# Reordering the sample-state steps of the GLA heads and the accumulation order of the sample-output matmuls

A Trainium2 kernel in raw Bass, reviewed for correctness before it was run.

## The reference

~~~python
import jax, jax.numpy as jnp
from jax import lax
import numpy as np
D_MODEL = 1024
BATCH = 1
SEQ = 512
DEPTH = 2
DEC_BATCH = 8
DEC_SEQ = 16
PAST_LEN = 512
CHUNK = 64
QBLOCK = 128
N_A = DEPTH // 2
N_B = DEPTH - N_A
H_A = 4
DK_A = D_MODEL // 2 // H_A
DV_A = D_MODEL // H_A
KD_A = H_A * DK_A
VD_A = H_A * DV_A
GATE_RANK = 16
GATE_TAU = 16.0
IN_A = 2 * KD_A + 2 * VD_A + GATE_RANK
H_B = 8
NOPE = 128
ROPE = 64
V_B = D_MODEL // H_B
VD_B = H_B * V_B
Q_LORA = 384
KV_LORA = 256
IN_B = Q_LORA + VD_B
ROPE_BASE = 10000.0
EPS = 1e-6
kernel_name = "yoco_gla_mla_streaming_step"
def rmsnorm(x, g):
    xf = x.astype(jnp.float32)
    y = xf * lax.rsqrt(jnp.mean(xf * xf, axis=-1, keepdims=True) + EPS)
    return (y * g.astype(jnp.float32)).astype(x.dtype)
def rope(x, pos):
    half = ROPE // 2
    inv = jnp.power(ROPE_BASE, -jnp.arange(half, dtype=jnp.float32) / half)
    ang = pos.astype(jnp.float32)[:, None] * inv[None, :]
    shp = (1, pos.shape[0]) + (1,) * (x.ndim - 3) + (half,)
    cos = jnp.cos(ang).reshape(shp)
    sin = jnp.sin(ang).reshape(shp)
    xf = x.astype(jnp.float32)
    x1, x2 = xf[..., :half], xf[..., half:]
    return jnp.concatenate([x1 * cos - x2 * sin, x2 * cos + x1 * sin], axis=-1).astype(x.dtype)
def gla_chunk_step(S, blk):
    q, k, v, g = blk
    C = q.shape[2]
    b = jnp.cumsum(g, axis=2)
    b_last = b[:, :, -1:, :]
    qe = q * jnp.exp(b)
    scores = jnp.einsum('bhtk,bhsk->bhts', qe, k * jnp.exp(-b))
    causal = jnp.tril(jnp.ones((C, C), dtype=bool))
    scores = jnp.where(causal, scores, 0.0)
    o = jnp.einsum('bhts,bhsv->bhtv', scores, v) + jnp.einsum('bhtk,bhkv->bhtv', qe, S)
    S_new = jnp.exp(b_last[:, :, 0, :])[..., None] * S + jnp.einsum(
        'bhsk,bhsv->bhkv', k * jnp.exp(b_last - b), v)
    return S_new, o
def gla_core(q, k, v, g, S0):
    B, H, T, _ = q.shape
    c = min(CHUNK, T)
    n = T // c
    def split(a):
        return a.reshape(B, H, n, c, a.shape[-1]).transpose(2, 0, 1, 3, 4)
    S, o = lax.scan(gla_chunk_step, S0, (split(q), split(k), split(v), split(g)))
    o = o.transpose(1, 2, 0, 3, 4).reshape(B, H, T, v.shape[-1])
    return o, S
def gla_layer(x, S0, norm_pre, w_in, w_gate2, b_gate, head_norm, w_out, norm_post):
    B, T, _ = x.shape
    h = rmsnorm(x, norm_pre)
    proj = h @ w_in
    q, k, v, gate, glr = jnp.split(
        proj, [KD_A, 2 * KD_A, 2 * KD_A + VD_A, 2 * KD_A + 2 * VD_A], axis=-1)
    z = (glr @ w_gate2 + b_gate).astype(jnp.float32)
    g = jax.nn.log_sigmoid(z) / GATE_TAU
    def heads(a, d):
        return a.astype(jnp.float32).reshape(B, T, H_A, d).transpose(0, 2, 1, 3)
    o, S = gla_core(heads(q, DK_A) * (DK_A ** -0.5), heads(k, DK_A), heads(v, DV_A),
                    heads(g, DK_A), S0.astype(jnp.float32))
    o = rmsnorm(o.transpose(0, 2, 1, 3), head_norm.reshape(H_A, DV_A)).reshape(B, T, VD_A)
    o = o.astype(x.dtype) * jax.nn.silu(gate)
    return x + rmsnorm(o @ w_out, norm_post), S
def shared_kv(x, pos, kv_norm, kv_w_down, kv_latent_norm):
    h = rmsnorm(x, kv_norm)
    lat = h @ kv_w_down
    ckv = rmsnorm(lat[..., :KV_LORA], kv_latent_norm)
    krope = rope(lat[..., KV_LORA:], pos)
    return ckv, krope
def expand_kv(ckv, krope, w_uk, w_uv):
    B, S, _ = ckv.shape
    k_nope = (ckv @ w_uk).reshape(B, S, H_B, NOPE)
    k = jnp.concatenate(
        [k_nope, jnp.broadcast_to(krope[:, :, None, :], (B, S, H_B, ROPE)).astype(k_nope.dtype)], axis=-1)
    v = (ckv @ w_uv).reshape(B, S, H_B, V_B)
    return k, v
def mla_attend(q, k, v, q_offset):
    B, T, H, D = q.shape
    S = k.shape[1]
    blk = min(QBLOCK, T)
    n = T // blk
    scale = D ** -0.5
    k_chunk = jnp.arange(S) // CHUNK
    qb = q.reshape(B, n, blk, H, D).transpose(1, 0, 2, 3, 4)
    def one(args):
        qi, i = args
        q_chunk = (q_offset + i * blk + jnp.arange(blk)) // CHUNK
        s = jnp.einsum('bqhd,bshd->bhqs', qi, k).astype(jnp.float32) * scale
        s = jnp.where(k_chunk[None, :] <= q_chunk[:, None], s, -jnp.inf)
        p = jax.nn.softmax(s, axis=-1).astype(v.dtype)
        return jnp.einsum('bhqs,bshd->bqhd', p, v)
    o = lax.map(one, (qb, jnp.arange(n)))
    return o.transpose(1, 0, 2, 3, 4).reshape(B, T, H, v.shape[-1])
def mla_layer(x, k, v, pos, q_offset, norm_pre, w_in, q_norm, w_uq, w_out, norm_post):
    B, T, _ = x.shape
    h = rmsnorm(x, norm_pre)
    proj = h @ w_in
    q_lat, gate = proj[..., :Q_LORA], proj[..., Q_LORA:]
    q = (rmsnorm(q_lat, q_norm) @ w_uq).reshape(B, T, H_B, NOPE + ROPE)
    q = jnp.concatenate([q[..., :NOPE], rope(q[..., NOPE:], pos)], axis=-1)
    o = mla_attend(q, k, v, q_offset).reshape(B, T, VD_B) * jax.nn.silu(gate)
    return x + rmsnorm(o @ w_out, norm_post)
def trunk(x, gla_state0, cache_ckv, cache_krope, pos_offset,
          a_norm_pre, a_w_in, a_w_gate2, a_b_gate, a_head_norm, a_w_out, a_norm_post,
          kv_norm, kv_w_down, kv_latent_norm, kv_w_uk, kv_w_uv,
          b_norm_pre, b_w_in, b_q_norm, b_w_uq, b_w_out, b_norm_post):
    T = x.shape[1]
    pos = pos_offset + jnp.arange(T)
    states = []
    ckv_new = krope_new = k_sh = v_sh = None
    for layer in range(DEPTH):
        if layer == N_A:
            ckv_new, krope_new = shared_kv(x, pos, kv_norm, kv_w_down, kv_latent_norm)
            if cache_ckv is None:
                ckv_all, krope_all = ckv_new, krope_new
            else:
                ckv_all = jnp.concatenate([cache_ckv.astype(ckv_new.dtype), ckv_new], axis=1)
                krope_all = jnp.concatenate([cache_krope.astype(krope_new.dtype), krope_new], axis=1)
            k_sh, v_sh = expand_kv(ckv_all, krope_all, kv_w_uk, kv_w_uv)
        if layer < N_A:
            x, S = gla_layer(x, gla_state0[layer], a_norm_pre[layer], a_w_in[layer], a_w_gate2[layer],
                             a_b_gate[layer], a_head_norm[layer], a_w_out[layer], a_norm_post[layer])
            states.append(S)
        else:
            j = layer - N_A
            x = mla_layer(x, k_sh, v_sh, pos, pos_offset, b_norm_pre[j], b_w_in[j], b_q_norm[j],
                          b_w_uq[j], b_w_out[j], b_norm_post[j])
    return x, jnp.stack(states), ckv_new, krope_new
def setup_inputs(seed: int = 0) -> dict:
    key = jax.random.key(seed)
    ks = jax.random.split(key, 24)
    f32 = jnp.float32
    def w(k, shape, fan_in):
        return jax.random.normal(k, shape, f32) * (fan_in ** -0.5)
    def g(k, shape):
        return 1.0 + 0.05 * jax.random.normal(k, shape, f32)
    return {
        "x_prompt": jax.random.normal(ks[0], (BATCH, SEQ, D_MODEL), f32),
        "x_sample": jax.random.normal(ks[1], (DEC_BATCH, DEC_SEQ, D_MODEL), f32),
        "state_gla": jax.random.normal(ks[2], (N_A, DEC_BATCH, H_A, DK_A, DV_A), f32),
        "cache_ckv": jax.random.normal(ks[3], (DEC_BATCH, PAST_LEN, KV_LORA), f32),
        "cache_krope": jax.random.normal(ks[4], (DEC_BATCH, PAST_LEN, ROPE), f32),
        "a_norm_pre": g(ks[5], (N_A, D_MODEL)),
        "a_w_in": w(ks[6], (N_A, D_MODEL, IN_A), D_MODEL),
        "a_w_gate2": w(ks[7], (N_A, GATE_RANK, KD_A), GATE_RANK),
        "a_b_gate": 0.1 * jax.random.normal(ks[8], (N_A, KD_A), f32),
        "a_head_norm": g(ks[9], (N_A, VD_A)),
        "a_w_out": w(ks[10], (N_A, VD_A, D_MODEL), VD_A),
        "a_norm_post": g(ks[11], (N_A, D_MODEL)),
        "kv_norm": g(ks[12], (D_MODEL,)),
        "kv_w_down": w(ks[13], (D_MODEL, KV_LORA + ROPE), D_MODEL),
        "kv_latent_norm": g(ks[14], (KV_LORA,)),
        "kv_w_uk": w(ks[15], (KV_LORA, H_B * NOPE), KV_LORA),
        "kv_w_uv": w(ks[16], (KV_LORA, VD_B), KV_LORA),
        "b_norm_pre": g(ks[17], (N_B, D_MODEL)),
        "b_w_in": w(ks[18], (N_B, D_MODEL, IN_B), D_MODEL),
        "b_q_norm": g(ks[19], (N_B, Q_LORA)),
        "b_w_uq": w(ks[20], (N_B, Q_LORA, H_B * (NOPE + ROPE)), Q_LORA),
        "b_w_out": w(ks[21], (N_B, VD_B, D_MODEL), VD_B),
        "b_norm_post": g(ks[22], (N_B, D_MODEL)),
    }
def reference(x_prompt, x_sample, state_gla, cache_ckv, cache_krope,
              a_norm_pre, a_w_in, a_w_gate2, a_b_gate, a_head_norm, a_w_out, a_norm_post,
              kv_norm, kv_w_down, kv_latent_norm, kv_w_uk, kv_w_uv,
              b_norm_pre, b_w_in, b_q_norm, b_w_uq, b_w_out, b_norm_post):
    weights = (a_norm_pre, a_w_in, a_w_gate2, a_b_gate, a_head_norm, a_w_out, a_norm_post,
               kv_norm, kv_w_down, kv_latent_norm, kv_w_uk, kv_w_uv,
               b_norm_pre, b_w_in, b_q_norm, b_w_uq, b_w_out, b_norm_post)
    state0 = jnp.zeros((N_A, x_prompt.shape[0], H_A, DK_A, DV_A), jnp.float32)
    y_prompt, st_p, ckv_prompt, krope_prompt = trunk(x_prompt, state0, None, None, 0, *weights)
    past = cache_ckv.shape[1]
    y_sample, st_s, ckv_sample, krope_sample = trunk(x_sample, state_gla, cache_ckv, cache_krope,
                                                     past, *weights)
    state_gla_prompt = st_p.astype(x_prompt.dtype)
    state_gla_sample = st_s.astype(state_gla.dtype)
    return (y_prompt, y_sample, state_gla_prompt, state_gla_sample,
            ckv_prompt, krope_prompt, ckv_sample, krope_sample)
_drawn_inputs = setup_inputs
def setup_inputs(seed=0):
    import zlib
    import numpy as np
    out = dict(_drawn_inputs(seed))
    spreads = {}
    factors = {}
    for name, (base, spread) in spreads.items():
        noise = np.random.default_rng([zlib.crc32(name.encode()), seed]).standard_normal(out[name].shape)
        drawn = base * np.exp(spread * noise) if base else spread * noise
        out[name] = __import__('jax').numpy.asarray(drawn.astype(out[name].dtype))
    for name, factor in factors.items():
        out[name] = (out[name] * factor).astype(out[name].dtype)
    return out
~~~

## The kernel before

This version failed with a data race:

~~~text
RaceCondition: Single-core race (core 0)
WRITE(st_s_96) without proper synchronization with prior op READ(st_s_96) which is PE instruction #513, but this WRITE is only synchronized with PE instructions through #505.
Prior Instruction I-4360 :  PE Matmult out=[dt.float32@bank2_set:[[1024, 128], [1, 256]]] in=[dt.float32@st_s_96_set:[[2048, 128], [1, 256]], dt.float32@q_own_98_set:[[1024, 128], [1, 128]]] start_tensor_calc=False stop_tensor_calc=False tile_size=(128, 128) tile_position=(0, 0) 
Current Instruction I-2324 : DVE TensorTensor wait:S[state_in]>=16 out=[dt.float32@st_s_96_set:[[2048, 128], [1, 1024]]] in=[dt.float32@bank0_set:[[1024, 128], [1, 1024]], dt.float32@st_s_96_set:[[2048, 128], [1, 1024]]] op=AluOpType.add  update:S[vector_own]++1
~~~

Parts that the change does not touch are left out, as marked.

~~~python
import concourse.bass as bass
from concourse import mybir
from contextlib import ExitStack
P = 128
D = 1024
KD = D // P
SEQ = 512
SB, SL = 8, 16
PAST = 512
NP = SEQ // P
NT = NP + 1
TOK = NT * P
HALF = TOK // 2
HA, DK, DV = 4, 128, 256
RANK = 16
HB, NOPE, ROPE, VB = 8, 128, 64, 128
RH = ROPE // 2
QL, KL = 384, 256
KQ, KC = QL // P, KL // P
EPS = 1e-6
NEG = -float(2 ** 120)
SCALE = (NOPE + ROPE) ** -0.5
PIECE = 1024
NSTAGE = 3
NBANK = 4
# ... lines 26 to 31 left out
CONST, NCONST = columns((("ident", P), ("mask_p", P), ("mask_s", P), ("member", SB), ("cos", NT * RH), ("sin", NT * RH)))
CONST_R, NCONST_R = columns((("cum_p", P + 2), ("cum_s", P + 2), ("early", P), ("late", P), ("ones", P), ("others", 2 * P)))
# ... lines 34 to 60 left out
SLABS = slabs()
SLAB_NO = {name: n for n, name in enumerate(SLABS)}
PIECES = [(name, j) for name, pieces in SLABS.items() for j in range(len(pieces))]
PIECE_NO = {p: n for n, p in enumerate(PIECES)}
SLAB_NAMES = list(SLABS)
def stage_counts():
    count, out = [0] * NSTAGE, []
    for n, (name, j) in enumerate(PIECES):
        for w, k0, k1, *_ in SLABS[name][j]:
            count[n % NSTAGE] += 16 * (k1 - k0 if w == "uq_rope" else 1)
        out.append(count[n % NSTAGE])
    return out
STAGE_COUNT = stage_counts()
def steps():
    out = []
    def load(name):
        out.extend(("piece", name, j) for j in range(len(SLABS[name])))
    out += [("xn", 0), ("xn", 1)]
    load("glr")
    load(("v", 0))
    for t in range(NT):
        out += [("xT", "A", t)]
        if t + 2 < NT:
            out += [("xn", t + 2)]
        if t in (1, 3):
            out += [("vt", t // 2)]
    out += [("glr",), ("const",)]
    load(("qk", 0))
    for t in range(NT):
        out += [("z", t)]
    out += [("ln",), ("vt", 2), ("vt", 3), ("vt", 4)]
    for t in range(NT):
        out += [("lg", t), ("c", t)]
    out += [("lds", 0)]
    for h in range(HA):
        last = h + 1 == HA
        out += [("e", h), ("q", h), ("k", h), ("qlo", h), ("klo", h)]
        load(("g", h))
        if h:
            out += [("v", h)]
        out += [("kT", h)]
        if h:
            out += [("vs", h)]
        else:
            out += [("gt", h)]
        out += [("sc", h)]
        load(("wo", "A", 0) if last else ("qk", h + 1))
        if last:
            out += [("sclo", h), ("U", h), ("Us", h, 0), ("Us", h, 1), ("Slo", h), ("stp", h), ("sts", h), ("os", h), ("o", h), ("ldr",)]
            for t in range(NT):
                out += [("gl", t)]
                if t:
                    out += [("oT", t - 1)]
            load(("wo", "A", 1))
            out += [("oT", NT - 1)]
        else:
            if h:
                out += [("gt", h)]
            out += [("gts", h), ("sclo", h), ("U", h), ("Us", h, 0), ("Us", h, 1), ("Slo", h)]
            load(("v", h + 1))
            out += [("stp", h), ("os", h), ("o", h), ("sts", h), ("lds", h + 1)]
    project_out(out, load, "A")
    latent_layer(out, load)
    project_out(out, load, "B")
    return out
def project_out(out, load, ph):
    for s in range(3):
        out += [("y", ph, s), ("ys", ph, s)]
        if s < 2:
            load(("wo", ph, s + 2))
    if ph == "A":
        load("kvc")
    for t in range(NT + 3):
        if t < NT:
            out += [("yt", ph, t)]
            if ph == "A" and t == NT - 1:
                load("ql0")
        if ph == "A" and 0 <= t - 2 < NT:
            out += [("xT", "B", t - 2)]
        if ph == "A" and 0 <= t - 1 < NT:
            out += [("rx", t - 1)]
        if t < NT:
            out += [("r", ph, t), ("keep", t) if ph == "A" else ("oy", t)]
        if ph == "A" and 0 <= t - 3 < NT:
            out += [("lc", t - 3)]
def latent_layer(out, load):
    out += [("lcn",)]
    load("kq")
    out += [("qa",), ("qas",)]
    load(("gb", 3))
    out += [("kq",), ("kqs",), ("cn",), ("och",), ("qs",)]
    load(("gb", 2))
    out += [("gb", 3, 0), ("cT", 0), ("cT", 1), ("gb", 3, 1), ("cT", 2), ("cT", 3), ("cT", 4)]
    load("uqr")
    out += [("gb", 2, 0)] + [("qT", t) for t in range(NT)] + [("gb", 2, 1)]
    load(("gb", 1))
    out += [("qr", 0), ("gb", 1, 0), ("qr", 1), ("qrT", 0), ("qr", 2), ("qrT", 1), ("qr", 3), ("qrT", 2), ("qr", 4), ("gb", 1, 1)]
    load(("pre", 0))
    out += [("qrT", 3), ("qns", 0), ("wt", 0)]
    load(("pre", 1))
    load(("gb", 0))
    out += [("qrT", 4), ("qabs", 0), ("qns", 1), ("wt", 1)]
    load(("pre", 2))
    out += [("gb", 0, 0), ("qabs", 1), ("qns", 2), ("wt", 2), ("ldc", 0), ("ldc", 1), ("gb", 0, 1)]
    load(("pre", 3))
    load(("hd", 0))
# ... lines 167 to 169 left out
    for h in range(HB):
# ... lines 171 to 192 left out
        if more:
            out += [("sv", h)]
    out += [("cx", SB - 1), ("ldk",)]
    load(("wo", "B", 0))
    out += [("so",), ("soh",)]
    load(("wo", "B", 1))
PARTS = {
    "const": ("act",), "piece": ("sp", "pool", "act", "dve"), "lds": ("sp",), "sts": ("sp",), "stp": ("sp",), "ldr": ("sp",),
    "och": ("sp",), "ldc": ("sp",), "oy": ("sp",), "keep": ("sp",), "ldk": ("sp",), "yt": ("pe", "act"), "qns": ("pe", "act", "dve"), "xn": ("act", "pool", "dve"), "xT": ("pe", "act", "dve"), "glr": ("pe", "act"),
    "z": ("pe", "dve", "act"), "ln": ("act",), "lg": ("dve",), "c": ("pe", "act"), "e": ("act",),
    "q": ("pe", "dve", "act"), "k": ("pe", "dve", "act"), "qlo": ("dve",), "klo": ("dve",),
    "v": ("pe", "act", "dve"), "vs": ("pe", "act", "dve"), "kT": ("pe", "act", "dve"), "sc": ("pe", "dve", "act"),
    "sclo": ("dve",), "gt": ("pe", "act", "dve"), "gts": ("pe", "act", "dve"), "U": ("pe", "dve", "act"),
    "Slo": ("dve",), "os": ("pe", "act", "pool", "dve"), "o": ("pe", "act", "pool", "dve"), "Us": ("pe", "dve"),
    "oT": ("pe", "act", "dve"), "y": ("pe", "act", "dve"), "ys": ("pe", "act", "dve"), "r": ("pool", "dve", "act"),
    "rx": ("pool", "dve"), "lc": ("pe", "act", "dve"), "lcn": ("pool", "dve"), "vt": ("pe", "act", "dve"), "gl": ("pe", "act", "dve"),
# ... lines 209 to 220 left out
LAST_READER = {k: [e for e in p if e in ("act", "dve")][-1] for k, p in PARTS.items() if "pe" in p}
LAST_READER.update({k: "dve" for k in ("q", "k", "sc", "U")})
LAST_READER["S"] = LAST_READER["ss"] = LAST_READER["z"] = "act"
STEPS = steps()
# ... lines 225 to 231 left out
AT = count_parts()
def read_out(step):
    return ("dve", "r", *step[1:]) if step[0] == "yt" else (LAST_READER[step[0]], *step)
BANKED = [s for s in STEPS if "pe" in PARTS[s[0]]]
BANK_NO = {s: n for n, s in enumerate(BANKED)}
USERS = {"glr": ("glr",), "kvc": ("lc", NT - 1), "ql0": ("qas",), "kq": ("kqs",), "uqr": ("qr", NT - 1), "uv": ("so",)}
for _h in range(HA):
    USERS["qk", _h] = ("k", _h)
    USERS["v", _h] = ("vs", _h) if _h else ("vt", NT - 1)
    USERS["g", _h] = ("gts", _h) if _h + 1 < HA else ("gl", NT - 1)
for _ph in "AB":
    for _s in range(4):
# ... lines 244 to 248 left out
STAT = {}
for _name, _n in [(("x", t), 1) for t in range(NT)] + [(("x1", t), 1) for t in range(NT)] \
        + [(("o", h), NT) for h in range(HA)] + [(("y", ph, t), 4) for ph in "AB" for t in range(NT)] \
        + [(("yr", ph, t), 1) for ph in "AB" for t in range(NT)] + [(("lat",), NT), (("qa",), NT), (("qb",), NT)] \
        + [(("S", h, u), 2) for h in range(HB) for u in range(2)] + [(("ss", b), 1) for b in range(SB)]:
    STAT[_name] = (sum(b - a for a, b in STAT.values()), sum(b - a for a, b in STAT.values()) + _n)
NSTAT = max(b for _, b in STAT.values())
UNITS = ((3, 0), (2, 1))
KEY_UNITS = ((0, 3), (1, 2))
def program(nc, dram, outs):
    fp32, fp32r = mybir.dt.float32, mybir.dt.float32r
    ALU, ACT, AX = mybir.AluOpType, mybir.ActivationFunctionType, mybir.AxisListType
    MUL, ADD, SUB = ALU.mult, ALU.add, ALU.subtract
    (y_prompt, y_sample, st_prompt, st_sample, ckv_prompt, krope_prompt, ckv_sample, krope_sample) = outs
    kept = nc.dram_tensor("kept_rows", (P, NT, D), fp32, kind="Internal").ap()
# ... lines 264 to 269 left out
    with ctx:
        def sem(name):
            return ctx.enter_context(nc.semaphore(name))
# ... lines 273 to 315 left out
        tmp, kt = sb("tmp", [P, TOK]), sb("kt", [P, TOK])
        vv = pair("vv", [P, NT, DV])
        v_s = sb("v_s", [P, DV])
        z_at = place[0]
        qT, kT = pair("qT", [P, TOK]), pair("kT", [P, TOK])
        kn = pair("kn", [P, NT, DK])
        scT = pair("scT", [P, TOK])
        st_in = sb("st_in", [P, NP, DV])
        st = pair("st", [P, NP, DV])
        st_s = sb("st_s", [P, SB, DV])
        k_own = sb("k_own", [P, SB, DK])
        q_own = sb("q_own", [P, SB, P])
        th = st_in[:, :, :].rearrange("p t n -> p (t n)")
        place[0] = z_at
# ... lines 330 to 340 left out
        cn_s = pair("cn_s", [P, KL])
        qab = pair("qab", [P, KC, SB, HB * SL])
        temp_at = place[0]
        ckvn = sb("ckvn", [P, NT, KL])
# ... lines 345 to 355 left out
        place[0] = qS_at
        qS = sb("qS", [P, HB, SEQ], fp32r)
        qS_s_at = place[0]
        qS_s = sb("qS_s", [P, SB, HB, SL], fp32r)
        place[0] = qS_s_at
        oS_s = sb("oS_s", [P, HB, P], fp32r)
# ... lines 362 to 366 left out
        place[0] = hat_at
        qN = pair("qN", [P, SEQ])
        kN = pair("kN", [P, SEQ])
        sT = pair("sT", [P, KC, PAST])
        cn = pair("cn", [P, PAST // P, KL])
# ... lines 372 to 391 left out
        pb = [ctx.enter_context(nc.psum_tensor(f"bank{i}", [P, 2, 512], fp32)) for i in range(NBANK)]
# ... lines 393 to 414 left out
        stage_in = [sem(f"stage{i}_in") for i in range(NSTAGE)]
        state_in, state_out, final_out, rest_in, post_in = sem("state_in"), sem("state_out"), sem("final_out"), sem("rest_in"), sem("post_in")
        cache_in = [sem(f"cache{i}_in") for i in range(2)]
        latent_out, y_out, kept_out = sem("latent_out"), sem("y_out"), sem("kept_out")
# ... lines 419 to 444 left out
        def _(sp):
# ... lines 446 to 477 left out
            for step in STEPS:
# ... lines 479 to 485 left out
                elif kind == "lds":
# ... lines 487 to 489 left out
                    else:
                        after(sp, "pe", "c", NT - 1)
                    sp.dma_start(st_s[:, :, :], dram["state_gla"][0, :, h].rearrange("b k v -> k b v")).then_inc(state_in, 16)
                elif kind == "sts":
                    h = step[1]
                    after(sp, "dve", "Us", h, 1)
                    sp.dma_start(st_sample[0, :, h].rearrange("b k v -> k b v"), st_s[:, :, :]).then_inc(state_out, 16)
                elif kind == "stp":
                    h = step[1]
# ... lines 499 to 541 left out
        def _(pool):
# ... lines 543 to 547 left out
            def rms(name, width, count, factor=1.0):
# ... lines 549 to 553 left out
                return pool.tensor_scalar(r, r, factor, None, MUL)
            pool.memset(q_own[:, :, :], 0.0).then_inc(own_set, 1)
            pool.memset(glrT[:, :], 1.0).then_inc(ones_set, 1)
            link(pool.memset(minus_half[:, :], -0.5))
# ... lines 558 to 794 left out
        def _(dve):
# ... lines 796 to 816 left out
            for step in STEPS:
# ... lines 818 to 832 left out
                elif kind in ("xT", "oT"):
                    t = step[-1]
                    c = slice(t * P, (t + 1) * P)
                    last = low(hat[1][:, :, c], row.rearrange("p (k n) -> p k n", n=P), hat[0][:, :, c])
                elif kind == "z":
# ... lines 838 to 844 left out
                elif kind == "q":
# ... lines 846 to 851 left out
                    link(dve.scalar_tensor_tensor(tmp[:, :].rearrange("p (a n) -> p a n", a=2), v, DK ** -0.5,
                                                  Ep[:, :].rearrange("p (a n) -> p a n", a=2), MUL, MUL))
                    for b in range(SB):
                        last = dve.tensor_copy(q_own[:, b, b * SL:(b + 1) * SL], tmp[:, SEQ + b * SL:SEQ + (b + 1) * SL])
                elif kind == "k":
                    last = tt(kt[:, :].rearrange("p (a n) -> p a n", a=2), bank[:, :, 0:HALF], Em[:, :].rearrange("p (a n) -> p a n", a=2), MUL)
# ... lines 858 to 863 left out
                elif kind == "sc":
                    tt(tmp[:, 0:SEQ].rearrange("p (t n) -> p t n", n=P), bank[:, 0, :].rearrange("p (t n) -> p t n", n=P),
                       times(cst("mask_p"), NP), MUL)
                    last = tt(tmp[:, SEQ:TOK], bank[:, 1, 0:P], cst("mask_s"), MUL)
                elif kind == "sclo":
                    after(dve, "act", "sc", step[1])
                    last = low(scT[1][:, :], tmp[:, :], scT[0][:, :])
                elif kind == "v":
                    last = low(vv[1][:, 0:NP, :], row.rearrange("p (t n) -> p t n", n=DV), vv[0][:, 0:NP, :])
                elif kind == "vt":
                    last = low(vv[1][:, step[1], :], bank[:, 0, 0:DV], vv[0][:, step[1], :])
                elif kind == "gl":
                    t = step[1]
# ... lines 877 to 880 left out
                elif kind == "vs":
                    last = low(vv[1][:, NP, :], v_s[:, :], vv[0][:, NP, :])
                elif kind == "kT":
                    low(kn[1][:, :, :], row[:, 0:TOK].rearrange("p (t n) -> p t n", n=DK), kn[0][:, :, :])
                    last = tt(k_own[:, :, :], times(bank[:, 1, 0:P], SB), over(cst("member"), DK), MUL)
                elif kind == "gt":
                    h = step[1]
                    last = dve.scalar_tensor_tensor(rows[:, 0:NP, h * DV:(h + 1) * DV], th.rearrange("p (t n) -> p t n", n=DV), 1.0,
                                                    row.rearrange("p (t n) -> p t n", n=DV), ADD, MUL)
                elif kind == "gts":
                    h = step[1]
                    last = dve.scalar_tensor_tensor(rows[:, NP, h * DV:(h + 1) * DV], th[:, 0:DV], 1.0, bank[:, 0, 0:DV], ADD, MUL)
                elif kind == "U":
                    if step[1]:
                        dve.wait_ge(final_out, 16 * step[1])
                    for t in range(NP):
# ... lines 897 to 904 left out
                        else:
                            last = dve.tensor_scalar(st_in[:, 0, :], u, e_end, None, MUL)
                elif kind == "Slo":
                    after(dve, "act", "U", step[1])
                    last = low(st[1][:, 1:, :], st_in[:, 1:, :], st[0][:, 1:, :])
                elif kind == "Us":
                    _, h, j = step
                    dve.wait_ge(state_in, 16 * (h + 1))
                    v = st_s[:, 4 * j:4 * j + 4, :]
                    link(tt(v, row.rearrange("p (b n) -> p b n", n=DV), v, ADD))
                    for b in range(4 * j, 4 * j + 4):
                        e = Ep[:, SEQ + b * SL + SL - 1:SEQ + (b + 1) * SL]
                        last = dve.tensor_scalar(st_s[:, b, :], st_s[:, b, :], e, None, MUL)
                elif kind in ("o", "os"):
                    h = step[1]
                    for i, t in enumerate(range(NP) if kind == "o" else [NP]):
# ... lines 921 to 924 left out
                elif kind in ("y", "ys"):
                    _, ph, s = step
                    t = slice(0, NP) if kind == "y" else slice(NP, NT)
                    m = NP if kind == "y" else 1
                    y = rows if ph == "A" else y_rows
# ... lines 930 to 953 left out
                elif kind == "cT":
                    t = step[1]
                    c = slice(t * P, (t + 1) * P)
                    low(cT[1][:, :, c], bank[:, 0, 0:KL].rearrange("p (k n) -> p k n", n=P), cT[0][:, :, c])
                    last = low(krL[:, c], bank[0:ROPE, 1, 0:P], krS[0:ROPE, c])
                elif kind in ("qa", "qas", "kq", "kqs"):
                    t = slice(NP, NT) if kind[-1] == "s" else slice(0, NP)
                    n = t.stop - t.start
                    v = row[:, 0:n * 256].rearrange("p (t n) -> p t n", n=256)
# ... lines 963 to 971 left out
                elif kind == "qT":
                    t = step[1]
                    c = slice(t * P, (t + 1) * P)
                    last = low(qlT[1][:, :, c], bank[:, 0, 0:QL].rearrange("p (k n) -> p k n", n=P), qlT[0][:, :, c])
                elif kind == "gb":
# ... lines 977 to 990 left out
                elif kind == "qrT":
                    t = step[1]
                    last = low(rotary_to(t, slice(ROPE, P)), rotary_from(row, t), rotary_to(t, slice(0, ROPE)))
                elif kind == "qn":
                    last = low(qN[1][:, :], bank[:, 0, :], qN[0][:, :])
# ... lines 996 to 1021 left out
                elif kind == "O":
                    v = gateT[:, step[1], 0:SEQ]
                    last = tt(v, bank[:, 0, :], v, MUL)
                elif kind == "Oh":
                    h = step[1]
                    last = low(oT_lo[:, h, 0:SEQ], gateT[:, h, 0:SEQ], qS[:, h, :])
                elif kind == "ct":
                    last = low(sT[1][:, :, :], bank[:, :, :], sT[0][:, :, :])
# ... lines 1030 to 1045 left out
                elif kind == "so":
                    v = gateT[:, :, SEQ:TOK]
                    last = tt(v, row.rearrange("p (h n) -> p h n", n=P), v, MUL)
                elif kind == "soh":
                    last = low(oT_lo[:, :, SEQ:TOK], gateT[:, :, SEQ:TOK], oS_s[:, :, :])
                last.then_inc(done["dve"], 1)
                dve.wait_ge(done["dve"], AT["dve"][step])
        @block.tensor
        def _(pe):
            def mm3(out, a, b, first, last):
                pe.matmul(out, a[0], b[0], start=first, stop=False)
                pe.matmul(out, a[0], b[1], start=False, stop=False)
                return pe.matmul(out, a[1], b[0], start=False, stop=last)
            def cut(pair_, *idx):
                return tuple(x[idx] for x in pair_)
            A_ = slice(None)
            def natural(row, name, tiles, cols, kts, src):
                w = [x[:, :].rearrange("p (j m) -> p j m", m=PIECE)[:, :, 0:4 * cols].rearrange("p j (k n) -> p j k n", n=cols) for x in weights(name)]
                for i, t in enumerate(tiles):
                    for k in range(kts):
                        last = mm3(row[:, i * 256:i * 256 + cols], cut(src, A_, k, slice(t * P, (t + 1) * P)) if src else outT(k, t),
                                   cut(w, A_, k // 4, k % 4), k == 0, k == kts - 1)
                return last
            def outT(k, t):
# ... lines 1070 to 1072 left out
            for step in STEPS:
# ... lines 1074 to 1085 left out
                elif kind == "glr":
# ... lines 1087 to 1089 left out
                    for a in range(2):
                        for k in range(KD):
                            last = mm3(bank[0:RANK, a, 0:HALF], cut(w, A_, k), cut(hat, A_, k, slice(a * HALF, (a + 1) * HALF)), k == 0, k == KD - 1)
                elif kind == "z":
                    t = step[1]
                    after(pe, "act", "glr")
                    pe.wait_ge(gate_in, 32)
                    last = pe.matmul(bank[:, 0, :], glrT[:, t * P:(t + 1) * P], gate_w[:, :], start=True, stop=True)
                elif kind == "c":
                    t = step[1]
# ... lines 1100 to 1102 left out
                    for h in range(HA):
                        o = bank[:, h // 2, (h % 2) * (P + 2):(h % 2 + 1) * (P + 2)]
                        pe.matmul(o, lg[0][:, t, h * DK:(h + 1) * DK], m, start=True, stop=False)
                        last = pe.matmul(o, lg[1][:, t, h * DK:(h + 1) * DK], m, start=False, stop=True)
                elif kind in ("q", "k"):
                    h = step[1]
# ... lines 1109 to 1111 left out
                    for a in range(2):
                        for k in range(KD):
                            last = mm3(bank[:, a, 0:HALF], cut(w, A_, k), cut(hat, A_, k, slice(a * HALF, (a + 1) * HALF)), k == 0, k == KD - 1)
                elif kind in ("vt", "gl"):
                    t = step[1]
                    name = ("v", 0) if kind == "vt" else ("g", HA - 1)
                    ready(name)
                    if kind == "vt":
                        after(pe, "dve", "xT", "A", t)
                    last = natural(row, name, [t], DV, KD, hat)
                elif kind in ("v", "vs", "gt", "gts"):
                    name = ("v" if kind[0] == "v" else "g", step[1])
                    ready(name)
                    last = natural(row, name, [NP] if kind[-1] == "s" else range(NP), DV, KD, hat)
                elif kind == "kT":
                    after(pe, "dve", "k", step[1])
                    for t in range(NT):
                        last = pe.transpose(row[:, t * P:(t + 1) * P], kt[:, t * P:(t + 1) * P], ident)
                elif kind == "sc":
                    h = step[1]
                    after(pe, "dve", "klo", h)
                    for t in range(NT):
                        c = slice(t * P, (t + 1) * P)
                        last = mm3(row[:, c], cut(kT, A_, c), cut(qT, A_, c), True, True)
                elif kind == "U":
                    after(pe, "dve", *(("v", step[1]) if step[1] else ("vt", NT - 1)))
                    after(pe, "dve", "kT", step[1])
                    for t in range(NP):
                        last = mm3(row[:, t * DV:(t + 1) * DV], cut(kn, A_, t), cut(vv, A_, t), True, True)
                elif kind == "Us":
                    _, h, j = step
                    after(pe, "act", *(("vs", h) if h else ("vt", NT - 1)))
                    for b in range(4):
                        last = pe.matmul(row[:, b * DV:(b + 1) * DV], k_own[:, 4 * j + b, :], v_s[:, :], start=True, stop=True)
                elif kind == "o":
                    h = step[1]
                    after(pe, "dve", "sclo", h)
                    after(pe, "dve", "Slo", h)
                    for t in range(NP):
                        c = slice(t * P, (t + 1) * P)
                        o = row[:, t * DV:(t + 1) * DV]
                        last = mm3(o, cut(scT, A_, c), cut(vv, A_, t), True, t == 0)
                        if t:
                            last = mm3(o, cut(qT, A_, c), cut(st, A_, t), False, True)
                elif kind == "os":
                    h = step[1]
                    after(pe, "dve", "sclo", h)
                    after(pe, "dve", *(("vs", h) if h else ("vt", NT - 1)))
                    pe.wait_ge(state_in, 16 * (h + 1))
                    c = slice(SEQ, TOK)
                    mm3(row[:, 0:DV], cut(scT, A_, c), cut(vv, A_, NP), True, False)
                    for b in range(SB):
                        last = pe.matmul(row[:, 0:DV], q_own[:, b, :], st_s[:, b, :], start=False, stop=b == SB - 1)
                elif kind in ("y", "ys"):
                    _, ph, s = step
                    ready(("wo", ph, s))
                    after(pe, "dve", *(("oT", NP - 1 if kind == "y" else NP) if ph == "A" else ("Oh", HB - 1) if kind == "y" else ("soh",)))
                    last = natural(row, ("wo", ph, s), range(NP) if kind == "y" else [NP], 256, KD, hat if ph == "A" else None)
                elif kind == "yt":
                    _, ph, t = step
                    ready(("wo", ph, 3))
                    last = natural(row, ("wo", ph, 3), [t], 256, KD, hat if ph == "A" else None)
                elif kind == "lc":
                    ready("kvc")
                    after(pe, "dve", "xT", "B", step[1])
                    last = natural(row, "kvc", [step[1]], KL, KD, hat)
                elif kind == "cT":
                    t = step[1]
                    after(pe, "dve", "kqs")
                    for c in range(KC):
                        pe.transpose(bank[:, 0, c * P:(c + 1) * P], ckvn[:, t, c * P:(c + 1) * P], ident)
                    last = pe.transpose(bank[0:ROPE, 1, 0:P], krn[:, t, :], ident)
                elif kind in ("qa", "qas"):
                    ready("ql0")
                    last = natural(row, "ql0", range(NP) if kind == "qa" else [NP], 256, KD, hat)
                elif kind in ("kq", "kqs"):
                    ready("kq")
                    last = natural(row, "kq", [NP] if kind == "kqs" else range(NP), ROPE + QL - 256, KD, hat)
                elif kind == "qT":
                    t = step[1]
                    after(pe, "dve", "qs")
                    for k in range(KQ):
                        last = pe.transpose(bank[:, 0, k * P:(k + 1) * P], qln[:, t, k * P:(k + 1) * P], ident)
                elif kind == "gb":
                    _, s, j = step
                    ready(("gb", s))
                    w = [x[:, :].rearrange("p (k n) -> p k n", n=256) for x in weights(("gb", s))]
                    for a in range(2):
                        for k in range(KD):
                            last = mm3(bank[:, a, 0:HALF], cut(w, A_, k, slice(j * P, (j + 1) * P)), cut(hat, A_, k, slice(a * HALF, (a + 1) * HALF)), k == 0, k == KD - 1)
                elif kind == "qr":
                    t = step[1]
                    ready("uqr")
                    after(pe, "dve", "qT", NT - 1)
                    for g in range(2):
                        w = [x[:, g * PIECE:g * PIECE + KQ * 256].rearrange("p (k n) -> p k n", n=256) for x in weights("uqr")]
                        for k in range(KQ):
                            last = mm3(bank[:, 0, g * 256:(g + 1) * 256], cut(qlT, A_, k, slice(t * P, (t + 1) * P)), cut(w, A_, k), k == 0, k == KQ - 1)
                elif kind == "qrT":
                    t = step[1]
# ... lines 1212 to 1214 left out
                elif kind == "qn":
# ... lines 1216 to 1218 left out
                    for k in range(KQ):
                        last = mm3(bank[:, 0, :], cut(w, A_, k), cut(qlT, A_, k, slice(0, SEQ)), k == 0, k == KQ - 1)
                elif kind == "qns":
                    ready(("pre", step[1]))
                    for i in range(2):
                        w = [x[:, i * PIECE:i * PIECE + KQ * NOPE].rearrange("p (k n) -> p k n", n=NOPE) for x in weights(("pre", step[1]))]
                        for k in range(KQ):
                            last = mm3(bank[:, 0, i * P:(i + 1) * P], cut(w, A_, k), cut(qlT, A_, k, slice(SEQ, TOK)), k == 0, k == KQ - 1)
                elif kind == "wt":
                    for j, x in enumerate(weights(("pre", step[1]))):
# ... lines 1229 to 1232 left out
                elif kind == "kh":
                    h = step[1]
                    w = [x[:, KQ * NOPE:(KQ + KC) * NOPE].rearrange("p (k n) -> p k n", n=P) for x in weights(("hd", h))]
                    for c in range(KC):
                        last = mm3(bank[:, 0, :], cut(w, A_, c), cut(cT, A_, c, slice(0, SEQ)), c == 0, c == KC - 1)
                elif kind == "vh":
                    w = [cut(weights(("hd", 2 * step[1] + c)), A_, slice((KQ + KC) * NOPE, (KQ + KC) * NOPE + 2 * VB)) for c in range(KC)]
                    ready(("hd", 2 * step[1] + 1))
                    for t in range(NP):
                        for c in range(KC):
                            last = mm3(row[:, t * 2 * VB:(t + 1) * 2 * VB], cut(cT, A_, c, slice(t * P, (t + 1) * P)), w[c], c == 0, c == KC - 1)
                elif kind == "qabs":
                    after(pe, "act", "wt", step[1])
                    after(pe, "dve", "qns", step[1])
                    for i in range(2):
                        for c in range(KC):
                            j = (i * KC + c) * P
                            last = mm3(bank[:, 0, j:j + P], cut(wT, A_, slice(j, j + P)), cut(qN_s, A_, slice(i * P, (i + 1) * P)), True, True)
                elif kind == "S":
                    _, h, u = step
# ... lines 1253 to 1255 left out
                    for j, i in enumerate(UNITS[u]):
                        q, keys = slice(i * P, (i + 1) * P), slice(0, (i + 1) * P)
                        o = bank[:, j, keys]
                        mm3(o, cut(qN, A_, q), cut(kN, A_, keys), True, False)
                        pe.matmul(o, qS[:, h, q], krS[:, keys], start=False, stop=False)
                        pe.matmul(o, qS[0:ROPE, h, q], krL[:, keys], start=False, stop=False)
                        last = pe.matmul(bank[:, j, q], cst_r("early", 1), cst_r("late", 1), start=False, stop=True)
                elif kind == "T":
                    _, h, u = step
# ... lines 1265 to 1269 left out
                elif kind == "O":
# ... lines 1271 to 1273 left out
                    for s, u, at in ((s, u, n * (NP - KEY_UNITS[u][0]) * P) for u in range(2) for n, s in enumerate(KEY_UNITS[u])):
                        last = mm3(bank[:, 0, s * P:SEQ], cut(vN, A_, s, slice((h % 2) * VB, (h % 2 + 1) * VB)),
                                   cut(pT[u], A_, slice(at, at + (NP - s) * P)), s == 0, (u, s) == (1, KEY_UNITS[1][-1]))
                elif kind == "ct":
                    b = step[1]
# ... lines 1279 to 1286 left out
                elif kind == "ss":
# ... lines 1288 to 1290 left out
                    for o, keys, kr, kl in ((bank[:, 0, :], sT, skS[:, :], skL[:, :]),
                                            (bank[:, 1, 0:P], cut(cT, A_, A_, slice(SEQ, TOK)), krS[:, SEQ:TOK], krL[:, SEQ:TOK])):
                        for c in range(KC):
                            mm3(o, cut(qab, A_, c, b), cut(keys, A_, c), c == 0, False)
                        q = qS_s[:, b, :, :].rearrange("p h n -> p (h n)")
                        pe.matmul(o, q, kr, start=False, stop=False)
                        last = pe.matmul(o, q[0:ROPE, :], kl, start=False, stop=keys is sT)
                    a, _b = CONST_R["others"]
                    at = a + P - b * SL
                    last = pe.matmul(bank[:, 1, 0:P], cst_r("ones", 1), const_r[0:1, at:at + P], start=False, stop=True)
                elif kind == "st":
                    b = step[1]
# ... lines 1303 to 1305 left out
                elif kind == "sv":
# ... lines 1307 to 1310 left out
                    for s in range(NT):
                        last = mm3(bank[:, 0, 0:KL], cut(spT, A_, slice(s * P, (s + 1) * P)), cut(cn, A_, s) if s < NT - 1 else cut(cn_s, A_, A_), s == 0, s == NT - 1)
                elif kind == "cx":
                    after(pe, "dve", "sv", step[1])
                    for c in range(KC):
                        last = pe.transpose(bank[:, 0, c * P:(c + 1) * P], ctxn[:, c * P:(c + 1) * P], ident)
                elif kind == "so":
                    ready("uv")
                    after(pe, "dve", "cx", SB - 1)
                    w = [x[:, :].rearrange("p (k n) -> p k n", n=HB * VB) for x in weights("uv")]
                    for h in range(HB):
                        for c in range(KC):
                            ctx_h = [x[:, c, :, h * SL:(h + 1) * SL] for x in qab]
                            last = mm3(row[:, h * P:(h + 1) * P].rearrange("p (b n) -> p b n", n=SL), cut(w, A_, c, slice(h * VB, (h + 1) * VB)), ctx_h, c == 0, c == KC - 1)
                last.then_inc(done["pe"], 1)
_INS = ["x_prompt", "x_sample", "state_gla", "cache_ckv", "cache_krope", "a_norm_pre", "a_w_in", "a_w_gate2", "a_b_gate",
        "a_head_norm", "a_w_out", "a_norm_post", "kv_norm", "kv_w_down", "kv_latent_norm", "kv_w_uk", "kv_w_uv",
        "b_norm_pre", "b_w_in", "b_q_norm", "b_w_uq", "b_w_out", "b_norm_post"]
_GAINS = ["a_norm_pre", "a_head_norm", "kv_norm", "b_norm_pre", "b_q_norm"]
_OUTS = [(1, SEQ, D), (SB, SL, D), (1, 1, HA, DK, DV), (1, SB, HA, DK, DV), (1, SEQ, KL), (1, SEQ, ROPE), (SB, SL, KL), (SB, SL, ROPE)]
def constants():
# ... lines 1332 to 1341 left out
    cum_s[:, :P] = before * same * tau
    pos = np.concatenate([np.arange(SEQ), PAST + np.arange(P) % SL]).astype(np.float32)
    inv = np.power(np.float32(10000.0), -np.arange(RH, dtype=np.float32) / np.float32(RH)).astype(np.float32)
    ang = (pos[:, None] * inv[None, :]).reshape(NT, P, RH).transpose(1, 0, 2).reshape(P, NT * RH)
    row = np.ones((P, 1), np.float32)
    others = np.full(2 * P, NEG, np.float32)
    others[P:P + SL] = 0.0
    const = [np.eye(P), before, before * same, (i[:, None] // SL == np.arange(SB)[None, :]), np.cos(ang), np.sin(ang)]
    const_r = [cum_p, cum_s, row * (1 - half.T * 0 - (i >= P // 2)[None, :]), row * np.where(i >= P // 2, NEG, 0.0)[None, :], row * np.ones((1, P)), row * others[None, :]]
    return [np.ascontiguousarray(np.concatenate(x, axis=1).astype(np.float32)) for x in (const, const_r)]
def kernel(**inputs):
# ... lines 1353 to 1355 left out
    from concourse.bass_utils import run_bass_kernel_spmd as _run
    nc = _bacc.Bacc("TRN2", target_bir_lowering=False, num_devices=1)
    arrays, dram = {}, {}
    data = {name: _np.ascontiguousarray(inputs[name]) for name in _INS}
# ... lines 1360 to 1362 left out
    for name, a in data.items():
        arrays[f"in_{name}_dram"] = a
        dram[name] = nc.dram_tensor(f"in_{name}_dram", a.shape, _mybir.dt.from_np(a.dtype), kind="ExternalInput").ap()
    outs = [nc.dram_tensor(f"out_{i}_dram", shape, _mybir.dt.float32, kind="ExternalOutput").ap() for i, shape in enumerate(_OUTS)]
# ... lines 1367 to 1370 left out
~~~

## The change

The sample output of each GLA head needs the incoming state, while the state update changes `st_s` in place. The change schedules `os` ahead of both `Us` steps and `sts`, and moves `Slo` and `stp` forward with it. The update then follows the last read of the old state on the tensor queue. Inside `os` the eight state matmuls now open the PSUM group and the intra-chunk product closes it, so the state part need not wait for `sclo`.

~~~diff
--- before.py
+++ after.py
@@ -105,9 +105,9 @@
             out += [("gt", h)]
         out += [("sc", h)]
         load(("wo", "A", 0) if last else ("qk", h + 1))
         if last:
-            out += [("sclo", h), ("U", h), ("Us", h, 0), ("Us", h, 1), ("Slo", h), ("stp", h), ("sts", h), ("os", h), ("o", h), ("ldr",)]
+            out += [("sclo", h), ("U", h), ("Slo", h), ("stp", h), ("os", h), ("Us", h, 0), ("Us", h, 1), ("sts", h), ("o", h), ("ldr",)]
             for t in range(NT):
                 out += [("gl", t)]
                 if t:
                     out += [("oT", t - 1)]
@@ -115,11 +115,11 @@
             out += [("oT", NT - 1)]
         else:
             if h:
                 out += [("gt", h)]
-            out += [("gts", h), ("sclo", h), ("U", h), ("Us", h, 0), ("Us", h, 1), ("Slo", h)]
+            out += [("gts", h), ("sclo", h), ("U", h), ("Slo", h), ("stp", h), ("os", h), ("Us", h, 0), ("Us", h, 1), ("sts", h)]
             load(("v", h + 1))
-            out += [("stp", h), ("os", h), ("o", h), ("sts", h), ("lds", h + 1)]
+            out += [("o", h), ("lds", h + 1)]
     project_out(out, load, "A")
     latent_layer(out, load)
     project_out(out, load, "B")
     return out
@@ -1154,15 +1154,14 @@
                         if t:
                             last = mm3(o, cut(qT, A_, c), cut(st, A_, t), False, True)
                 elif kind == "os":
                     h = step[1]
+                    pe.wait_ge(state_in, 16 * (h + 1))
+                    for b in range(SB):
+                        pe.matmul(row[:, 0:DV], q_own[:, b, :], st_s[:, b, :], start=b == 0, stop=False)
                     after(pe, "dve", "sclo", h)
                     after(pe, "dve", *(("vs", h) if h else ("vt", NT - 1)))
-                    pe.wait_ge(state_in, 16 * (h + 1))
-                    c = slice(SEQ, TOK)
-                    mm3(row[:, 0:DV], cut(scT, A_, c), cut(vv, A_, NP), True, False)
-                    for b in range(SB):
-                        last = pe.matmul(row[:, 0:DV], q_own[:, b, :], st_s[:, b, :], start=False, stop=b == SB - 1)
+                    last = mm3(row[:, 0:DV], cut(scT, A_, slice(SEQ, TOK)), cut(vv, A_, NP), False, True)
                 elif kind in ("y", "ys"):
                     _, ph, s = step
                     ready(("wo", ph, s))
                     after(pe, "dve", *(("oT", NP - 1 if kind == "y" else NP) if ph == "A" else ("Oh", HB - 1) if kind == "y" else ("soh",)))
~~~

## The check

The check is the build for the chip, then a run in the instruction-level simulator with its race detector on. The run must end, and the outputs must be finite and agree with the reference within bounds. The ways it can end:

A. it passes
B. a data race: two accesses to the same memory (SBUF, PSUM or DRAM) that nothing orders, a PSUM bank conflict among them
C. a semaphore race: a wait that different increments can meet, or an increment or clear that is not ordered with a wait and can change what the wait sees
D. deadlock or hang: instructions wait on each other for ever, whether the build finds the cycle, the simulator stops, or the run times out
E. NaN or inf turns up in an output or on the way
F. wrong values: finite, but they differ from the reference by more than the check allows
G. a read of memory that was never written or still holds another tile's data, or an access out of bounds
H. the build refuses the kernel: no space, an operand or instruction that the hardware rules do not allow, or a check of the builder such as low-precision accumulation
I. the chip stops the program with an error

## The review, before the run

**The reported race on `st_s`.** The reference multiplies `qe` by the old state, so `os` must read `st_s` before `Us` overwrites it.
- The old PE order was `U`, `Us 0`, `Us 1`, `os`. Counting PE instructions for head 0 gives 501 through `U`, so `Us 0` ends at #505 and the first `q_own` matmul is #513. These are the numbers in the message.
- The new PE order is `U`, `os`, `Us 0`, `Us 1`. The DVE update waits for its own PE step, as the "through #505" wording shows, and that count now includes all of `os`. The Trainium skill's TensorE page says matmuls complete in program order. This race is closed for every head.

**`st_s` across heads.**
- `sts` waits `after(sp, "dve", "Us", h, 1)`. The hidden branch of `lds` very likely waits on `state_out`.
- `lds(h+1)` therefore follows `sts(h)`, DVE `Us(h,1)`, PE `Us(h,1)` and PE `os(h)`.
- `state_in` rises by 16 per head, and both waiters use `16 * (h + 1)`. The next increment cannot arrive before either wait has passed.

**`q_own` read earlier.** The state matmuls now precede `after(pe, "dve", "sclo", h)`. PE `U` of the same head has already waited on DVE `kT`, which follows DVE `q`, the writer of `q_own`. The next write, in `q(h+1)`, follows PE `q(h+1)` and so follows `os(h)`. Safe.

**PSUM group.** `start=b == 0` opens columns 0:256 of one bank. Seven matmuls accumulate, then `mm3(..., False, True)` adds three more and stops. All have 128 output rows and the same columns. By the Trainium skill's PSUM page, the first matmul clears the bits and the rest add. The terms are the same; only the rounding order changes.

**Bank rotation.** With four banks the order is `sc`, `gts`, `U`, `os`, `Us 0`, `Us 1`, `o` for h = 0.
- `Us 0` reuses the bank of `sc`, `Us 1` that of `gts`, and `o` that of `U`.
- `q(1)` reuses the bank of `os`.
- Each releasing reader comes earlier in `STEPS`. `BANK_NO` and `AT` are rebuilt from the list.

**Deadlock.** Every visible wait names an earlier step, or an earlier part of the same step. SP now issues `sts` before its part of the `v` `piece` steps. DVE reaches `Us` before it consumes those pieces, so SP is delayed but not blocked. `final_out` and `state_out` still gain 16 per head.

**`k_own` and `v_s`.** They are rewritten by DVE `kT(h+1)` and ACT `vs(h+1)`. Both wait for PE steps after `Us(h,1)`. Safe.

**`st_in`, `th` and `st`.** PE `o` still waits on DVE `Slo`, which follows `U`. `stp` only moves earlier on SP. Safe as far as shown.

**Least trust: `Ep`.** DVE `Us` reads `Ep` for its decay, and ACT `e(h+1)` rewrites `Ep`; `e` has no PE part.
- In the old order `Slo` followed `Us` on DVE. ACT `o(h)` waited on PE `o(h)`, which waited on `Slo(h)`, so `e(h+1)` was ordered after `Us(h,1)` for free.
- Now `Slo` precedes `Us`, and PE `o` waits only for `sclo`, `Slo` and the bank of `U`. None of these covers `Us`.
- `q(h+1)` would wait for `os(h)`, and `v(h+1)` for `Us(h,1)`, but both come too late for `e`.
- Safety now needs an explicit wait in the omitted ACT branch, such as one on `("Us", h - 1, 1)`. The author does write redundant data waits: PE `o` waits for both `sclo` and `Slo`. `e` is a step whose overwrite hazard has to be considered by itself, so such a wait is likely but not visible.
- Without it the detector would report ACT writing `Ep` against the DVE read at head 1.

**Later phases.** SP is ordered after `Us` through `sts`, and PE `y` waits on DVE `oT`. Regions reused after the last head therefore stay ordered. Shapes, dtypes and allocations are unchanged.

Chances: A 66%, B 21%, C 2%, D 3%, E 1%, F 4%, G 1%, H 1%, I 1%.

Forecast: A

## The result

The version passed the check.

## Why

**The race that decided the earlier try.** The message sets a DVE write of `st_s` in `Us` against PE read #513, synchronized "through #505". In the old order the first `q_own` matmul follows three matmuls of `mm3` in `os` and four of `Us 1`. Eight back from #513 is the last matmul of `Us 0`. The wait value `S[state_in]>=16` makes this head 0, and `bank0` against `bank2` for `os` fits `Us 0`, two banks earlier in a rotation over `NBANK = 4`. So the add waited for its own PE step, and `os` came later on PE.

The new list puts `("os", h)` before `("Us", h, 0), ("Us", h, 1)`. PE finishes a step with `last.then_inc(done["pe"], 1)`, so the same DVE wait now also covers the eleven matmuls of `os`. The lists for the last head and for the other heads were both changed. Putting `os` between the two `Us` steps would have protected only the half of `st_s` that `Us 1` writes (not run).

**The next load of `st_s`.** `sts` waits on `after(sp, "dve", "Us", h, 1)`, and that DVE part follows `os` through PE. `state_in` rises by 16 per head, and both waits ask for `16 * (h + 1)`. The wait by which `lds(h+1)` follows the store lies in lines left out. The pass is consistent with it.

**The PSUM group.** `start=b == 0` opens the group once, and the seven other state matmuls add. `mm3(row[:, 0:DV], ..., False, True)` adds three more and closes it. All eleven write the same columns and 128 rows. If the old arguments `True, False` had stayed in `mm3`, its first matmul would have started the group again, and on a chip that would have dropped the state part (not run). `last` is taken from `mm3`, so `done["pe"]` counts after the final product. Taken from the state loop, it would have come three matmuls early (not run).

**`q_own` read before `sclo`.** The state matmuls no longer sit behind that wait. They need `q_own` from DVE `q`. PE `U` just before them waits with `after(pe, "dve", "kT", step[1])`, and DVE `kT` follows DVE `q`. The two waits that `mm3` needs, for `scT` and `vv`, still stand before it.

**Banks.** For head 0 the order is `sc`, `gts`, `U`, `os`, `Us 0`, `Us 1`, `o`. `o` takes the bank of `U` and the next head's `q` takes the bank of `os`. Each reuse is four banked steps later, and `BANK_NO` is rebuilt from `STEPS`.

**`Ep`.** DVE `Us` reads its decay there, and `Ep` is, to all appearance, rewritten for the next head by `e`, an ACT-only step whose code is left out. Before the change DVE did `Us` and then `Slo`, and PE `o` waits for `Slo`, so ACT's part of `o` came after both. Now `Slo` precedes `Us`, and the visible waits of PE `o` do not cover `Us`. The race detector found no conflict, so some wait orders the two. The ACT code is left out, so whether a wait in `e` itself orders the two is not settled by the lines shown.

The agreement with the reference shows that the new rounding order stays within the bounds. It does not show by how much.

## On a chip

No run on a chip is shown. The Trainium skill's ScalarE page says the chip evaluates functions such as `exp` from piecewise cubic tables with per-function error budgets, so the chip's margin against the reference is open if the simulator evaluates them differently. Nothing shown measures speed either, so any gain or loss from the new order is unknown.

## The review in hindsight

The forecast was right. The deciding step was to tie "#513" and "through #505" to steps: `Us 0` ends at #505 and the first `q_own` matmul is #513. From that it followed that the DVE add waits for its own PE step, so moving `os` ahead on PE closes this race.

The review also found a protection that the move took away. `Slo` used to carry `Us` into the order seen by ACT, and `Ep` lost that path. It held that safety now needs "an explicit wait in the omitted ACT branch", and kept 21% for B. With the ACT lines left out, keeping some doubt was fair.

There is a gap. The bank rotation was worked out for head 0 only. From head 1 on, `gt` comes after `sc`, and in the last head the `gt` and `gts` steps are gone, so the reuse partners differ. For example, `Us 0` takes the bank of `gt` in heads 1 and 2 and that of `vs` in the last head. These are safe by the same reasoning, but the review did not count them.

## What to carry to other kernels

When a step that overwrites a buffer in place races with a reader on another engine, check whether the writer's existing wait would cover the reader if the reader simply came earlier in that engine's queue. Then list what the old order protected for free: each step that moved may have carried another engine past a read, as `Slo` did for `Ep`. When matmuls of one PSUM group are reordered, check that exactly the first one issued has the start flag and that the completion count hangs on the new last one.
